# A change to a kernel

A Trainium2 kernel in raw Bass. Each change is traced through the code before it is run; then its result is given, and at the end why.

## The inputs

From the reference program:

~~~python
D_MODEL = 1024
BATCH = 1
SEQ = 256
DEPTH = 1
RET_WIDTH = D_MODEL
RET_HEADS = 8
RET_HEAD_DIM = RET_WIDTH // RET_HEADS
RET_CHUNK = 128
ROPE_BASE = 10000.0
LRU_WIDTH = D_MODEL
LRU_BLOCKS = 8
LRU_BLOCK_DIM = LRU_WIDTH // LRU_BLOCKS
LRU_C = 8.0
CONV_WIDTH = 4
MIX_WIDTH = RET_WIDTH + LRU_WIDTH
IN_SPLITS = (RET_WIDTH, 2 * RET_WIDTH, 3 * RET_WIDTH, 4 * RET_WIDTH, 4 * RET_WIDTH + LRU_WIDTH)
IN_WIDTH = 4 * RET_WIDTH + 2 * LRU_WIDTH
NORM_EPS = 1e-6
D_MIX = D_MODEL
HEAD_DIM = 64
ATTN_WIDTH = D_MIX // 2
CONV_WIDTH_2 = D_MIX // 4
POOL_WIDTH = D_MIX - ATTN_WIDTH - CONV_WIDTH_2
N_ATTN_HEADS = ATTN_WIDTH // HEAD_DIM
POOL_WINDOWS = (2, 4, 8, 16)
N_POOL_GROUPS = len(POOL_WINDOWS)
POOL_GROUP = POOL_WIDTH // N_POOL_GROUPS
CONV_K = 3
MOBA_BLOCK = 256
MOBA_TOP_K = 3
NUM_BUCKETS = 32
MAX_DISTANCE = 1024
D_FF = ((8 * D_MODEL // 3 + 255) // 256) * 256
IN_COLS = 3 * ATTN_WIDTH + 3 * CONV_WIDTH_2 + POOL_WIDTH
DEEPNORM_ALPHA = (2.0 * DEPTH) ** 0.25
def setup_inputs(seed=0):
    out = dict(first_inputs(seed))
    for name, value in second_inputs(seed + 1).items():
        if name != "x":
            out[name + "_2"] = value
    for name, value in third_inputs(seed + 2).items():
        if name != "x":
            out[name + "_3"] = value
    return out
def setup_inputs(seed=0):
    import zlib
    import numpy as np
    out = dict(_drawn_inputs(seed))
    spreads = {}
    factors = {'conv_b': 3.721,
     'gate_a_b': 8.0,
     'gate_x_b': 8.0,
     'mem_norm_3': 8.0,
     'ffn1_norm_3': 5.315,
     'xattn_norm_3': 8.0,
     'ffn2_norm_3': 5.523,
     'rwkv_w1_3': 8.0,
     'rwkv_w2_3': 8.0,
     'rwkv_a0_3': 6.872,
     'rwkv_k_k_3': 8.0,
     'rwkv_k_a_3': 5.341,
     'rwkv_ln_w_3': 6.423,
     'rwkv_ln_b_3': 8.0,
     'gmlp_v_norm_3': 33.467,
     'gmlp_b_s_3': 5.336}
    for name, (base, spread) in spreads.items():
        noise = np.random.default_rng([zlib.crc32(name.encode()), seed]).standard_normal(out[name].shape)
        drawn = base * np.exp(spread * noise) if base else spread * noise
        out[name] = __import__('jax').numpy.asarray(drawn.astype(out[name].dtype))
    for name, factor in factors.items():
        out[name] = (out[name] * factor).astype(out[name].dtype)
    return out
~~~

## The kernel

This version passes the check below. Parts that the changes do not touch are left out, as marked.

~~~python
import math
from contextlib import ExitStack
import numpy as np
import concourse.bass as bass
from concourse import mybir
F32 = mybir.dt.float32
ALU = mybir.AluOpType
ACT = mybir.ActivationFunctionType
AX = mybir.AxisListType
P = 128
T = 256
C = 1024
KB = C // P
# ... lines 14 to 18 left out
EPS = 1e-6
def plan():
# ... lines 21 to 28 stand in the diff
              ("l1_ffn1",) + ffn[1:], ("gm_u", 8, 0), ("gm_v", 8, 0), ("gm_out", 0, 8),
              ("l1_xq", 4, 0), ("l1_xo", 0, 4), ("l1_ffn2",) + ffn[1:]]
# ... lines 31 to 36 left out
PLAN = plan()
N_UNITS = -(-PLAN["end"][0] // UNITS) * UNITS
PARAMS = [("norm_in_g", 8), ("conv_w", 32), ("conv_b", 8), ("gate_a_b", 8), ("gate_x_b", 8),
          ("lru_lambda", 8), ("norm_out_g", 8),
          ("conv_w_2", 6), ("pool_scale_2", 2), ("ln1_g_2", 8), ("ln1_b_2", 8), ("ffn_conv_w_2", 132),
# ... lines 42 to 51 left out
def constants():
# ... lines 53 to 66 left out
    inv = (f(10000.0) ** (-np.arange(0, P, 2, dtype=f) / f(P))).astype(f)
    ang = np.arange(T, dtype=f)[None, :] * inv[:, None]
# ... lines 69 to 126 left out
    def step(self, ins):
        self.n += 1
        ins.then_inc(self.sem, 1)
        self.eng.wait_ge(self.sem, self.n)
# ... lines 131 to 133 left out
        self.S = Sems(nc, ctx)
# ... lines 135 to 140 left out
        self.xn = sb("xn", [P, KB, T])
# ... lines 142 to 148 left out
        self.work = [sb(f"work{i}", [P, KB, T]) for i in range(NWORK)]
# ... lines 150 to 153 left out
        self.pad = sb("pad", [P, KB, T + 4])
# ... lines 155 to 159 left out
    def p(self, name, j=0, n=1):
        return self.par[:, PCOL[name] + j:PCOL[name] + j + n]
    def c(self, name):
        a, b = CCOL[name]
        return self.con[:, a:b]
# ... lines 165 to 170 left out
    def wait_read(self, eng, q, j=None):
        v = q // BANKS + 1
        eng.wait_ge(self.S[f"bank_read{q % BANKS}"], v if j is None else j + v)
# ... lines 174 to 204 left out
def norm_units(c, pe, name, k):
    n0, q0 = PLAN[name]
# ... lines 207 to 209 left out
    pe.wait_ge(c.S["xn_ready"], 8 * NK[k] + 8)
# ... lines 211 to 248 left out
def rms_vector(c, dve, name, out):
    rms_recip(c, dve, NK[name])
    dve.wait_ge(c.S["xg_ready"], 8 * GAINED.index(name) + 8)
    for b in range(KB):
        c.nc.vector.tensor_tensor(out[:, b, :], c.xg[:, b, :], c.rstd[:, 0:T], ALU.mult)\
            .then_inc(c.S["xn_ready"], 1)
def rms_vector_gain(c, dve, k, gain, out, src):
    rms_recip(c, dve, k)
    for b in range(KB):
        c.nc.vector.scalar_tensor_tensor(out=out[:, b, :], in0=src[:, b, :], scalar=c.p(*gain(b)),
                                         in1=c.rstd[:, 0:T], op0=ALU.mult, op1=ALU.mult)\
            .then_inc(c.S["xn_ready"], 1)
def rescaled(c, dve, name, u, out):
    n0, q0 = PLAN[name]
# ... lines 263 to 271 left out
def add_residual(c, dve, name, n, scale, gain=None):
# ... lines 273 to 293 left out
    n0, q0 = PLAN[name]
# ... lines 295 to 323 left out
def swiglu_scalar(c, act, name, f):
    n0, q0 = PLAN[name]
    def body(i, j):
        if i == 0:
            c.wait_read(act, q0)
            src = c.t1[:, 0, :]
        else:
            c.wait_done(act, gu_unit(n0, i), j)
            src = c.bank(q0 + 2 * i)
# ... lines 333 to 340 left out
    n0, q0 = PLAN[name]
# ... lines 342 to 348 left out
        ch.step(c.nc.vector.scalar_tensor_tensor(out=c.t1[:, 0, :], in0=c.th[:, 0, :], scalar=1.0,
                                                 in1=c.t1[:, 0, :], op0=ALU.add, op1=ALU.mult))
# ... lines 351 to 369 left out
NORMS = ["b1_in", "b1_out", "mem", "l0_ffn1", "l0_mix", "l0_x", "l0_ffn2",
# ... lines 371 to 377 left out
def b1_scalar(c, act):
    S, nc, W = c.S, c.nc, c.work
# ... lines 380 to 383 left out
    n0, q0 = PLAN["b1_xlru"]
# ... lines 385 to 390 left out
    nc.scalar.activation(c.small[:, 8:16], c.small[:, 0:8], ACT.Exp, scale=-1.0).then_inc(S["b1_exp"], 1)
# ... lines 392 to 405 left out
    n0, q0 = PLAN["b1_q"]
# ... lines 407 to 413 left out
    n0, q0 = PLAN["b1_v"]
# ... lines 415 to 446 left out
def b1_tensor(c, pe):
    S, nc, W = c.S, c.nc, c.work
# ... lines 449 to 451 left out
        n0, q0 = PLAN["b1_xlru"]
        p_unit(c, pe, n0 + u, q0 + u, c.xn)
    n0, q0 = PLAN["b1_q"]
# ... lines 455 to 477 left out
    n0, q1 = PLAN["b1_v"]
# ... lines 479 to 525 left out
    n0, _ = PLAN["b1_out"]
    pe.wait_ge(S["b1_cen"], 4)
    pe.wait_ge(S["b1_var_read"], 4)
    for u in range(8):
        pe.wait_ge(S["b1_y"] if u < 4 else S["b1_y_lru"], u % 4 + 1)
        src = W[0] if u < 4 else W[7]
        d_unit(c, pe, n0 + u, lambda k: src[:, 2 * (u % 4) + k, :], u == 0, u == 7)
def b1_vector(c, dve, ch):
    S, nc, W = c.S, c.nc, c.work
# ... lines 535 to 537 left out
    v.memset(c.pad[:, :, 0:4], 0.0).then_inc(S["b1_pad"], 1)
# ... lines 539 to 560 left out
    ch.step(v.scalar_tensor_tensor(out=s[:, 40:48], in0=s[:, 40:48], scalar=2.0, in1=s[:, 16:24],
                                   op0=ALU.mult, op1=ALU.add))
# ... lines 563 to 568 left out
    def conv(b):
        _, q0 = PLAN["b1_xlru"]
# ... lines 571 to 573 left out
        for tap in range(1, 4):
# ... lines 575 to 580 left out
    def rotate(u):
        _, q0 = PLAN["b1_q"]
        dst = W[u // 4][:, 2 * (u % 4):2 * (u % 4) + 2, :].rearrange("p a b -> p (a b)")
# ... lines 584 to 589 left out
        v.tensor_tensor(dst, dst, c.t1[:, u % 2, :], ALU.add).then_inc(S["b1_rotated"], 1)
    def decay(n):
# ... lines 592 to 594 left out
        v.scalar_tensor_tensor(out=W[5][:, n, :], in0=tmp[:, 1, :], scalar=1.0, in1=W[5][:, n, :],
                               op0=ALU.add, op1=ALU.mult).then_inc(S["b1_ix"], 1)
        dve.wait_ge(S["b1_gate_ready"], 4 * n + 4)
        ch.step(v.scalar_tensor_tensor(out=W[6][:, n, :], in0=e1, scalar=1.0, in1=th,
                                       op0=ALU.add, op1=ALU.mult))
        ch.step(v.tensor_scalar(W[6][:, n, :], W[6][:, n, :], 1.0, None, ALU.add))
        v.scalar_tensor_tensor(out=W[7][:, n, :], in0=e2, scalar=1.0, in1=tf,
                               op0=ALU.add, op1=ALU.mult).then_inc(S["b1_gate_used"], 1)
# ... lines 603 to 617 left out
    def gate(u):
        dst = W[3 + u // 4][:, 2 * (u % 4):2 * (u % 4) + 2, :].rearrange("p a b -> p (a b)")
# ... lines 620 to 628 left out
        ch.step(v.scalar_tensor_tensor(out=W[0][sl], in0=W[0][sl], scalar=0.5, in1=W[9][sl],
                                       op0=ALU.mult, op1=ALU.mult))
# ... lines 631 to 645 left out
    for p in range(5):
# ... lines 647 to 658 left out
        if p < 4:
            dve.wait_ge(S["b1_mean"], p + 1)
            v.tensor_tensor(W[0][:, 2 * p:2 * p + 2, :].rearrange("p a b -> p (a b)"), c.t1[:, 0, :],
                            c.ps[:, 7, :], ALU.subtract).then_inc(S["b1_cen"], 1)
# ... lines 663 to 675 left out
    S, mm = c.S, c.nc.tensor.matmul
# ... lines 677 to 679 left out
        ins = mm(c.ps[:, 4, 0:T], c.c("mean_c"), c.h[:, b, :], start=b == 0, stop=b == KB - 1)
# ... lines 681 to 684 left out
        ins = mm(c.ps[:, 5, 0:T], c.c("mean_c"), c.sq[:, b, :], start=b == 0, stop=b == KB - 1)
# ... lines 686 to 688 left out
def ln_scalar(c, act, k):
    S = c.S
# ... lines 691 to 695 left out
    n0, q0 = PLAN[("mem_k", "mem_v")[k]]
    for u in range(4):
        c.wait_done(act, n0 + u)
        dst = c.work[8][:, 2 * u:2 * u + 2, :] if k == 0 else \
            token_view(c.work[9])[:, :, u * 256:u * 256 + 256]
        c.read(c.nc.scalar.activation(dst, c.bank(q0 + u).rearrange("p (m t) -> p m t", m=2), ACT.Copy), q0 + u)
def ln_vector(c, dve, k, n, gain, bias, ch):
    S, v = c.S, c.nc.vector
    for b in range(4):
        wait_bank(c, dve, ("b2_out", "b2_ffn")[k], n, b)
        v.scalar_tensor_tensor(
            out=c.h[:, 2 * b:2 * b + 2, :], in0=c.h[:, 2 * b:2 * b + 2, :], scalar=ALPHA,
            in1=c.ps[:, 4 + b, :].rearrange("p (m t) -> p m t", m=2), op0=ALU.mult, op1=ALU.add)\
# ... lines 709 to 711 left out
    for b in range(KB):
        v.tensor_tensor(c.h[:, b, :], c.h[:, b, :], c.ps[:, 4, 0:T], ALU.subtract)\
# ... lines 714 to 716 left out
    for b in range(KB):
        dve.wait_ge(S["ln_sq"], k + 1)
        ch.step(v.scalar_tensor_tensor(out=c.h[:, b, :], in0=c.h[:, b, :], scalar=c.p(gain, b),
                                       in1=c.rstd[:, 0:T], op0=ALU.mult, op1=ALU.mult))
        v.tensor_scalar(c.h[:, b, :], c.h[:, b, :], c.p(bias, b), None, ALU.add).then_inc(S["ln_out"], 1)
def b2_views(c):
    W = c.work
    class V:
# ... lines 725 to 727 left out
        cb, cc, cx, pin = (W[2][:, i:i + 2, :] for i in (0, 2, 4, 6))
        mix = W[3]
        logit = [W[6][:, 2 * i:2 * i + 2, :].rearrange("p a b -> p (a b)")[:, 0:384] for i in range(4)]
        pt = [W[8][:, 2 * i:2 * i + 2, :].rearrange("p a b -> p (a b)")[:, 0:384] for i in range(2)]
        sums = [W[5][:, 2 * i:2 * i + 2, :] for i in range(4)]
        pooled = W[1][:, 4:6, :]
# ... lines 734 to 740 stand in the diff
    pe.wait_ge(S["relb_loaded"], 16)
    pe.wait_ge(S["rstd_ready"], NK["b1_out"] + 1)
    mm(c.ps[0:8, 5, 0:384], c.relb[0:32, :], c.c("bucket_hot")[0:32, :], start=True, stop=True)\
        .then_inc(S["b2_bias_mm"], 1)
    for name in ("b2_k", "b2_v"):
        n0, q0 = PLAN[name]
        for u in range(2):
            p_unit(c, pe, n0 + u, q0 + u, c.h, token_major=name == "b2_v")
        if name == "b2_k":
            rms_tensor(c, pe, NK["mem"])
    pe.wait_ge(S["std_ready"], NK["mem"] + 1)
    _, qq = PLAN["b2_q"]
    pe.wait_ge(S["b2_bias_read"], 1)
    for s in range(11):
        if s < 8:
# ... lines 756 to 759 left out
            if s >= 2:
                pe.wait_ge(S["b2_logit"], s - 1)
# ... lines 762 to 769 stand in the diff
            pr = V.logit[hd % 4]
            pe.wait_ge(S["b2_prob"], hd + 1)
# ... lines 772 to 792 left out
    pe.wait_ge(S["b2_pooled"], 1)
    for b in range(2):
        ins = mm(c.ps[:, 5, b * T:b * T + T], c.wpool[:, b, :], V.pooled[:, b, :], start=True, stop=True)
    ins.then_inc(S["b2_pool_mm"], 1)
    n0, _ = PLAN["b2_out"]
    pe.wait_ge(S["b2_o_read"], 4)
    pe.wait_ge(S["b2_conv"], 1)
    pe.wait_ge(S["b2_pool"], 1)
    for u in range(4):
        d_unit(c, pe, n0 + u, lambda k: V.mix[:, 2 * u + k, :], u == 0, u == 3)
# ... lines 803 to 806 left out
def mem_unit(c, pe, u):
    n0, q0 = PLAN["mem_k" if u < 4 else "mem_v"]
    if u == 0:
        pe.wait_ge(c.S["xn_ready"], 8 * NK["mem"] + 8)
    p_unit(c, pe, n0 + u % 4, q0 + u % 4, c.work[7], token_major=u >= 4)
def b2_scalar(c, act):
    S, nc, V = c.S, c.nc, b2_views(c)
    act.wait_ge(S["mem_loaded"], 16)
    for b in range(4):
        squares(c, NK["mem"], b, c.work[7])
    n0, q0 = PLAN["b2_q"]
    for u in range(2, 6):
# ... lines 819 to 821 left out
        if u < 4:
            dst = (V.q if u < 2 else V.k)[:, 2 * (u % 2):2 * (u % 2) + 2, :]
            src = c.bank(q0 + u).rearrange("p (m t) -> p m t", m=2)
        else:
            dst = V.v[:, :, (u - 4) * 256:(u - 4) * 256 + 256]
            src = c.bank(q0 + u).rearrange("p (m n) -> p m n", m=2)
        c.read(nc.scalar.activation(dst, src, ACT.Copy), q0 + u)
    for s in range(11):
        if s < 8:
            act.wait_ge(S["b2_max"], s + 1)
            lg = V.logit[s % 4]
            nc.scalar.activation(lg[:, 0:P], lg[:, 0:P], ACT.Exp, bias=c.small[:, 2 * s:2 * s + 1],
# ... lines 834 to 842 stand in the diff
            hd = s - 2
# ... lines 844 to 847 left out
        if s >= 4 and s % 2 == 0:
            b = s // 2 - 2
            act.wait_ge(S["b2_o"], 2 * b + 2)
            nc.scalar.activation(V.mix[:, b, :], c.ps[:, 7, 256 * (b % 2):256 * (b % 2) + 256], ACT.Copy)\
                .then_inc(S["b2_o_read"], 1)
    ln_scalar(c, act, 0)
    n0, q0 = PLAN["b2_ffn"]
    def body(i, j):
        for g in range(2):
# ... lines 857 to 860 left out
            for m in range(2):
# ... lines 862 to 864 left out
                nc.scalar.activation(V.cv[2 * g + i % 2][:, m, :],
                                     c.bank(q)[:, m * T:m * T + T], ACT.Identity,
                                     scale=col("ffn_conv_w_2", 88 + blk), bias=col("ffn_conv_b_2", blk))\
                    .then_inc(S["b2_tap0"], 1)
        c.wait_read(act, q0 + 2 * i, j)
        nc.scalar.activation(c.th[:, i % 2, :], V.cv[i % 2].rearrange("p m t -> p (m t)"),
                             ACT.Tanh, scale=0.5).then_inc(S["b2_tanh"], 1)
    ffn_loop(act, body)
    ln_scalar(c, act, 1)
def b2_vector(c, dve, ch):
    S, nc, V = c.S, c.nc, b2_views(c)
    v = nc.vector
    for u in range(2):
        rescaled(c, dve, "b2_q", u, V.q[:, 2 * u:2 * u + 2, :])
    dve.wait_ge(S["b2_bias_mm"], 1)
    v.tensor_tensor(c.relg[0:8, :], c.ps[0:8, 5, 0:384], c.c("future")[0:8, :], ALU.add)\
        .then_inc(S["b2_bias_read"], 1)
    c.wait_read(dve, PLAN["b2_q"][1] + 1)
    rms_vector_gain(c, dve, NK["mem"], lambda b: ("mem_norm_3", b), c.work[7], c.work[7])
# ... lines 884 to 890 stand in the diff
            if s >= 4:
                dve.wait_ge(S["b2_turned"], s - 3)
            v.scalar_tensor_tensor(out=lg, in0=c.ps[:, 4 + s % 2, 0:384], scalar=0.125, in1=bias[:, s, :],
                                   op0=ALU.mult, op1=ALU.add).then_inc(S["b2_logit"], 1)
# ... lines 895 to 900 left out
        if s >= 1:
# ... lines 902 to 905 left out
            ch.step(v.tensor_scalar(lg[:, 0:P], lg[:, 0:P], m[:, 66:67], None, ALU.mult))
# ... lines 907 to 933 stand in the diff
                              ALU.mult)
        ch.step(ins) if b == 0 else ins.then_inc(S["b2_pool"], 1)
    ln_vector(c, dve, 0, PLAN["b2_out"][0] + 3, "ln1_g_2", "ln1_b_2", ch)
    n0, q0 = PLAN["b2_ffn"]
    def body(i, j):
        for g in range(2):
            q = q0 + 2 * i + g
            for tap in (1, 2):
                for m in range(2):
                    blk = 2 * i + m + (22 if g == 0 else 0)
                    k = PCOL["ffn_conv_w_2"] + 44 * (2 - tap) + blk
                    w = c.par[:, k:k + 1] if j is None else c.par[:, bass.ds(at(k, 4, j), 1)]
                    cv = V.cv[2 * g + i % 2][:, m, tap:T]
                    if tap == 1:
# ... lines 948 to 950 left out
                    ins = v.scalar_tensor_tensor(out=cv, in0=c.bank(q)[:, m * T:m * T + T - tap], scalar=w,
                                                 in1=cv, op0=ALU.mult, op1=ALU.add)
                    if g == 0 and tap == 2 and m == 1:
# ... lines 954 to 958 left out
        v.scalar_tensor_tensor(out=c.t1[:, i % 2, :], in0=c.th[:, i % 2, :], scalar=1.0,
                               in1=V.cv[i % 2].rearrange("p m t -> p (m t)"), op0=ALU.add, op1=ALU.mult)\
# ... lines 961 to 986 left out
def xattn_tensor(c, pe, i):
    S, nc, W, mm = c.S, c.nc, c.work, c.nc.tensor.matmul
    norm_units(c, pe, f"l{i}_xq", f"l{i}_x")
    n0, q0 = PLAN[f"l{i}_xq"]
    for u in range(2, 4):
        p_unit(c, pe, n0 + u, q0 + u, c.xn)
    if i == 0:
        for u in range(4):
            c.wait_read(pe, PLAN["mem_k"][1] + u)
# ... lines 996 to 1027 left out
    n0, _ = PLAN[f"l{i}_xo"]
# ... lines 1029 to 1031 left out
def xattn_scalar(c, act, i, r):
    S, nc, W = c.S, c.nc, c.work
    rms_scalar(c, act, NK[f"l{i}_x"], r)
    n0, q0 = PLAN[f"l{i}_xq"]
# ... lines 1036 to 1039 left out
    for s in range(7):
        if s < 4:
            act.wait_ge(S["x_max"], 4 * i + s + 1)
            for n in range(2):
                nc.scalar.activation(W[2][:, 2 * s + n, :], c.bank(q0 + s)[:, n * T:n * T + T], ACT.Exp,
                                     scale=1.0 / 16, bias=c.small[:, 4 * s + n:4 * s + n + 1],
# ... lines 1046 to 1062 left out
    S, W, v, m = c.S, c.work, c.nc.vector, c.small
# ... lines 1064 to 1066 left out
    _, q0 = PLAN[f"l{i}_xq"]
# ... lines 1068 to 1085 left out
    S, W, mm = c.S, c.work, c.nc.tensor.matmul
# ... lines 1087 to 1090 left out
    n0, q1 = PLAN["gm_v"]
# ... lines 1092 to 1105 left out
    n0, _ = PLAN["gm_out"]
# ... lines 1107 to 1110 left out
def gmlp_scalar(c, act, r):
    S, nc, W = c.S, c.nc, c.work
    rms_scalar(c, act, NK["l1_mix"], r)
    n1, q1 = PLAN["gm_u"]
    for u in range(8):
        dst = W[4 + u // 4][:, 2 * (u % 4):2 * (u % 4) + 2, :]
        if u < 2:
            c.wait_read(act, q1 + u)
            nc.scalar.activation(dst, dst, ACT.Gelu_apprx_tanh).then_inc(S["gm_u_first"], 1)
# ... lines 1120 to 1123 left out
    n0, q0 = PLAN["gm_v"]
    for u in range(8):
        c.wait_done(act, n0 + u)
        bank = c.bank(q0 + u).rearrange("p (m n) -> p m n", m=2)
        dst = [W[n][:, :, :].rearrange("p a b -> p (a b)")[:, u * 256:u * 256 + 256] for n in range(2)]
        nc.scalar.activation(dst[0], bank[:, 0, :], ACT.Gelu_apprx_tanh).then_inc(S["gm_v0"], 1)
# ... lines 1130 to 1137 left out
def gmlp_vector(c, dve, ch, gain):
    S, W, v, m = c.S, c.work, c.nc.vector, c.small
# ... lines 1140 to 1147 left out
    ch.step(v.tensor_reduce(m[:, 0:2], m[:, 16:32].rearrange("p (n u) -> p n u", n=2), AX.X, ALU.add))
    v.tensor_scalar(m[:, 2:4], m[:, 0:2], 1.0 / 2048, EPS, ALU.mult, ALU.add).then_inc(S["gm_ms"], 1)
# ... lines 1150 to 1156 left out
    for g in range(16):
# ... lines 1158 to 1163 left out
        v.scalar_tensor_tensor(out=sv.rearrange("p (n t) -> p n t", n=2),
# ... lines 1165 to 1168 left out
                               op0=ALU.mult, op1=ALU.add).then_inc(S["gm_sv_read"], 1)
# ... lines 1170 to 1173 left out
DECAY_SCALE = math.exp(-0.5)
def rw_views(c):
    W = c.work
    class V:
        bonus = c.pad[:, :, 0:T]
        vt, kt, bt = (token_view(w) for w in (c.sq, c.xn, W[3]))
        lora1 = c.table[:, :, 0:288]
        lora_wa = c.t1[:, :, :].rearrange("p a b -> p (a b)")
        lora_g = c.hid[:, :, :].rearrange("p a b -> p (a b)")
        lora_gt = c.th[:, :, :].rearrange("p a b -> p (a b)")[0:32, :]
# ... lines 1184 to 1189 stand in the diff
               c.t1[:, :, :].rearrange("p a b -> p (a b)").rearrange("p (i t) -> p i t", i=8)]
        sa = [c.std, c.rstd]
        state = c.hid[:, 0, :].rearrange("p (b i) -> p b i", b=8)
# ... lines 1193 to 1223 left out
def rw_tensor(c, pe):
    S, nc, W, V, mm = c.S, c.nc, c.work, rw_views(c), c.nc.tensor.matmul
    tr = nc.tensor.transpose
    rms_tensor(c, pe, NK["l0_mix"])
    for i, name in enumerate(("rw_r", "rw_k", "rw_v")):
        n0, q0 = PLAN[name]
        for u in range(4):
# ... lines 1231 to 1234 left out
            if i == 2 and u == 1:
                pe.wait_ge(S["rw_kk_sq"], 1)
                for b in range(KB):
                    ins = mm(c.ps[:, 4 + b // 2, (b % 2) * T:(b % 2) * T + T], c.c("sum_h"), c.xn[:, b, :],
# ... lines 1239 to 1251 left out
    for b in range(KB):
        o = slice(b * P, b * P + P)
        b0 = 4 * (1 - b % 2)
        if b > 1:
            pe.wait_ge(S["rw_z_read"], 3 * b - 3)
# ... lines 1257 to 1261 left out
    pe.wait_ge(S["rw_z_read"], 24)
    _, qv = PLAN["rw_v"]
# ... lines 1264 to 1270 stand in the diff
                ins = mm(c.ps[:, 4 + b // 2, (b % 2) * T:(b % 2) * T + T], c.c("sum_h"), W[6][:, b, :],
                         start=True, stop=True)
            ins.then_inc(S["rw_rk_sum"], 1)
        pe.wait_ge(S[ready[0]], ready[1])
        for g in range(4):
            if turn >= 4:
                pe.wait_ge(S["rw_turn_read"], turn - 3)
            for r in range(4):
                b, n = 4 * (g % 2) + r, g // 2
                ins = tr(c.ps[:, turn % 4, r * P:r * P + P], src[:, b, n * P:n * P + P], c.c("ident"))
# ... lines 1281 to 1288 stand in the diff
            pe.wait_ge(S["rw_x0_read"], 2)
# ... lines 1290 to 1293 left out
        for g in range(4):
            for r in range(4):
                _, e, b = rw_head(4 * g + r)
                rows = slice(64 * e, 64 * e + 64)
# ... lines 1298 to 1303 stand in the diff
                ins = tr(c.ps[:, 4 + g, r * P:r * P + P], V.low[:, 4 * g + r, :], c.c("ident"))
# ... lines 1305 to 1310 left out
        for l in range(1, 6):
            for g in range(4):
                pe.wait_ge(S["rw_inv"], vec_step(n, "x", l - 1, g))
                for r in range(4):
                    ins = mm(c.ps[:, 4 + g, r * P:r * P + P], V.low[:, 4 * g + r, :], V.inv[:, 4 * g + r, :],
                             start=True, stop=True)
                ins.then_inc(S["rw_inv_mm"], 1)
            for g in range(4):
# ... lines 1319 to 1323 left out
                if l < 5:
                    for r in range(4):
# ... lines 1326 to 1331 stand in the diff
                if j == 0:
# ... lines 1333 to 1344 left out
        for i in range(16):
            hd, e, b = rw_head(i)
            mm(c.ps[:, e, b * 64:b * 64 + 64], V.gk[:, i, :], V.vt[:, n, hd * 64:hd * 64 + 64],
               start=b == 0, stop=False, skip_group_check=True)
        for cc in range(2):
            ci = 2 * n + cc
            rows = slice(64 * cc, 64 * cc + 64)
# ... lines 1352 to 1356 left out
            def y_intra(hd):
                i = RW_PROBLEM[hd]
                return mm(c.ps[half(hd % 2), 4, cols(hd)], V.vt[rows, n, hd * 64:hd * 64 + 64],
# ... lines 1360 to 1363 left out
            def y_state(hd):
                e = hd % 2
                return mm(c.ps[half(e), 7 - 2 * e, cols(hd)], V.state[half(e), hd // 2, :],
                          W[7][half(e), hd // 2, tk], start=True, stop=True)
            def rhs(hd):
                e = hd % 2
                return mm(c.ps[rows, e, cols(hd)], W[0][half(e), hd // 2, tk], V.state[half(e), hd // 2, :],
                          start=False, stop=True, skip_group_check=True)
            def solve(hd):
                e = hd % 2
                return mm(c.ps[rows, 2 + e, cols(hd)], V.inv[rows, RW_PROBLEM[hd], rows],
                          V.x0[rows, e, cols(hd)], start=True, stop=True)
            def s_kv(hd):
                return mm(c.ps[half(hd % 2), 6, cols(hd)], V.kt[rows, n, hd * 64:hd * 64 + 64],
                          V.vt[rows, n, hd * 64:hd * 64 + 64], start=hd < 2, stop=False, skip_group_check=True)
            def s_sa(hd):
                return mm(c.ps[half(hd % 2), 6, cols(hd)], V.bt[rows, n, hd * 64:hd * 64 + 64],
# ... lines 1381 to 1388 left out
            if cc:
                pe.wait_ge(S["rw_x0_read"], ci)
            for b in range(8):
                other = 2 * b + 1 - cc
# ... lines 1393 to 1398 left out
            for b in range(8):
                y_state(2 * b + cc)
# ... lines 1401 to 1406 left out
            if ci < 3:
                for b in range(8):
                    s_kv(2 * b + cc)
# ... lines 1410 to 1419 left out
    pe.wait_ge(S["rw_x0_read"], 4)
# ... lines 1421 to 1433 stand in the diff
        pe.wait_ge(S["rw_out"], u + 1)
        d_unit(c, pe, n0 + u, lambda k: W[7][:, 2 * u + k, :], u == 0, u == 3)
def rw_scalar(c, act, r):
    S, nc, W, V = c.S, c.nc, c.work, rw_views(c)
    A = nc.scalar.activation
    rms_scalar(c, act, NK["l0_mix"], r)
    for i, name in enumerate(("rw_r", "rw_k", "rw_v")):
        n0, q0 = PLAN[name]
        dst = (W[7], W[1], W[2])[i]
        for u in range(4):
# ... lines 1444 to 1447 left out
            c.read(A(dst[:, 2 * u:2 * u + 2, :], c.bank(q0 + u).rearrange("p (m t) -> p m t", m=2),
                     ACT.Copy), q0 + u)
            if i == 2 and u == 0:
                act.wait_ge(S["rw_kk"], 8)
                A(c.xn[:, :, :], W[0][:, :, :], ACT.Square).then_inc(S["rw_kk_sq"], 1)
            if i == 2 and u == 2:
                act.wait_ge(S["rw_kk_sum"], 1)
                for g in range(4):
                    A(c.xn[:, 2 * g:2 * g + 2, :], c.ps[:, 4 + g, :].rearrange("p (m t) -> p m t", m=2),
                      ACT.Sqrt).then_inc(S["rw_norm"], 1)
    act.wait_ge(S["rw_lora_mm"], 1)
    A(c.sq[0:64, 0, :], c.ps[0:64, 4, 0:T], ACT.Tanh).then_inc(S["rw_lora_act"], 1)
    A(c.sq[64:128, 0, :], c.ps[64:128, 4, 0:T], ACT.Copy).then_inc(S["rw_lora_act"], 1)
    A(c.sq[:, 3, :], c.ps[:, 5, 0:T], ACT.Tanh, scale=0.5).then_inc(S["rw_lora_g"], 1)
    A(c.sq[0:32, 4, :], c.ps[0:32, 6, 0:T], ACT.Tanh, scale=0.5).then_inc(S["rw_lora_g"], 1)
    for b in range(KB):
        b0 = 4 * (1 - b % 2)
        act.wait_ge(S["rw_z_mm"], b + 1)
        A(W[3][:, b, :], c.ps[:, b0, 0:T], ACT.Sigmoid, bias=c.p("rwkv_w0_3", b)).then_inc(S["rw_z_read"], 1)
        A(W[4][:, b, :], c.ps[:, b0 + 1, 0:T], ACT.Sigmoid, bias=c.p("rwkv_a0_3", b)).then_inc(S["rw_z_read"], 1)
        A(W[5][:, b, :], c.ps[:, b0 + 2, 0:T], ACT.Copy).then_inc(S["rw_z_read"], 1)
    for turn in range(12):
# ... lines 1470 to 1489 stand in the diff
        for cc in range(2):
            ci = 2 * n + cc
            rows = slice(64 * cc, 64 * cc + 64)
            act.wait_ge(S["rw_x0"], ci + 1)
            A(V.x0[rows, :, :], c.ps[rows, 0:2, :], ACT.Copy).then_inc(S["rw_x0_read"], 1)
            act.wait_ge(S["rw_sa"], ci + 1)
            for e in range(2):
                A(V.sa[e][rows, :], c.ps[rows, 2 + e, :], ACT.Copy, scale=-1.0).then_inc(S["rw_sa_read"], 1)
            act.wait_ge(S["rw_y"], ci + 1)
            A(W[7][:, :, ci * 64:ci * 64 + 64], c.ps[:, 4, :].rearrange("p (b t) -> p b t", b=8), ACT.Copy)\
                .then_inc(S["rw_y_read"], 1)
# ... lines 1501 to 1508 stand in the diff
    S, W, V, v = c.S, c.work, rw_views(c), c.nc.vector
    def mix(i, m, b):
        v.scalar_tensor_tensor(out=W[1 + i][:, b, :], in0=W[0][:, b, :],
                               scalar=c.p("rwkv_mu_3", 8 * m + b), in1=c.xn[:, b, :],
                               op0=ALU.mult, op1=ALU.add).then_inc(S["rw_mix"], 1)
    rms_recip(c, dve, NK["l0_mix"])
    dve.wait_ge(S["xg_ready"], 8 * GAINED.index("l0_mix") + 8)
    for b in range(KB):
        v.tensor_tensor(c.xn[:, b, :], c.xg[:, b, :], c.rstd[:, 0:T], ALU.mult).then_inc(S["xn_ready"], 1)
        dve.wait_ge(S["xn_ready"], 8 * NK["l0_mix"] + b + 1)
        ch.step(v.tensor_scalar(W[0][:, b, 0:1], c.xn[:, b, 0:1], -1.0, None, ALU.mult))
        ch.step(v.tensor_tensor(W[0][:, b, 1:T], c.xn[:, b, 0:T - 1], c.xn[:, b, 1:T], ALU.subtract))
        mix(0, 0, b)
    for i, m in ((1, 2), (2, 3), (3, 1), (4, 4), (5, 5)):
        for b in range(KB):
            mix(i, m, b)
# ... lines 1525 to 1531 left out
    for g in range(4):
        sl = (slice(None), slice(2 * g, 2 * g + 2), slice(None))
        dve.wait_ge(S["rw_norm"], g + 1)
        ch.step(v.tensor_scalar(c.xn[sl], c.xn[sl], 1e-12, None, ALU.max))
        ch.step(v.reciprocal(c.xn[sl], c.xn[sl]))
        ch.step(v.tensor_tensor(W[0][sl], W[0][sl], c.xn[sl], ALU.mult))
    dve.wait_ge(S["rw_lora_g"], 2)
    v.tensor_scalar(c.sq[:, 1, :], c.sq[:, 3, :], 1.0, 0.5, ALU.add, ALU.mult).then_inc(S["rw_lora_act"], 1)
    v.tensor_scalar(c.sq[0:32, 2, :], c.sq[0:32, 4, :], 1.0, 0.5, ALU.add, ALU.mult)\
# ... lines 1541 to 1544 left out
    for b in range(KB):
        dve.wait_ge(S["rw_z_read"], 3 * b + 2)
        ch.step(v.tensor_tensor_scan(c.xn[:, b, :], c.c("reset"), W[3][:, b, :], 0.0, ALU.mult, ALU.add))
        ins = v.tensor_tensor(W[3][:, b, :], c.xn[:, b, :], W[3][:, b, :], ALU.subtract)
# ... lines 1549 to 1552 left out
        ch.step(v.tensor_scalar(W[6][:, b, :], W[4][:, b, :], -1.0, c.p("rwkv_k_a_3", b), ALU.add, ALU.mult))
        ch.step(v.scalar_tensor_tensor(out=W[1][:, b, :], in0=W[6][:, b, :], scalar=1.0,
                                       in1=W[1][:, b, :], op0=ALU.add, op1=ALU.mult))
        ch.step(v.tensor_tensor(W[4][:, b, :], W[4][:, b, :], W[0][:, b, :], ALU.mult))
        v.scalar_tensor_tensor(out=W[6][:, b, :], in0=W[7][:, b, :], scalar=c.p("rwkv_r_k_3", b),
# ... lines 1558 to 1572 stand in the diff
    dve.wait_ge(S["rw_rk_sum"], 1)
    for g in range(4):
        v.tensor_tensor(V.bonus[:, 2 * g:2 * g + 2, :], c.ps[:, 4 + g, :].rearrange("p (m t) -> p m t", m=2),
                        W[2][:, 2 * g:2 * g + 2, :], ALU.mult).then_inc(S["rw_bonus"], 1)
    def four(name):
        return c.c(name).rearrange("p (a t) -> p a t", a=1).to_broadcast([P, 4, P])
# ... lines 1579 to 1585 stand in the diff
        for g in range(4):
            dve.wait_ge(S["rw_inv_mm"], pe_step(n, "z", 0, g))
            v.tensor_tensor(rw_z4(V, g), bank(4 + g), four("level1"), ALU.mult).then_inc(S["rw_inv"], 1)
        for g in range(4):
            dve.wait_ge(S["rw_inv"], vec_step(n, "z", 0, g))
            v.tensor_tensor(V.inv[:, 4 * g:4 * g + 4, :], four("ident"), rw_z4(V, g), ALU.subtract)\
                .then_inc(S["rw_inv"], 1)
        for g in range(4):
            dve.wait_ge(S["rw_inv_mm"], pe_step(n, "zt", 0, g))
            v.tensor_tensor(V.invt[:, 4 * g:4 * g + 4, :], four("ident"), bank(g), ALU.subtract)\
                .then_inc(S["rw_inv"], 1)
        for l in range(1, 6):
# ... lines 1598 to 1601 left out
            for g in range(4):
                q4, x4 = V.inv[:, 4 * g:4 * g + 4, :], V.invt[:, 4 * g:4 * g + 4, :]
                dve.wait_ge(S["rw_inv_mm"], pe_step(n, "q", l, g))
                v.tensor_tensor(q4, q4, bank(g), ALU.subtract).then_inc(S["rw_inv"], 1)
                if l < 5:
                    dve.wait_ge(S["rw_inv_mm"], pe_step(n, "x", l, g))
                    v.tensor_tensor(x4, x4, bank(4 + g), ALU.subtract).then_inc(S["rw_inv"], 1)
        dve.wait_ge(S["rw_inv_mm"], pe_step(n, "q", 5, 3))
        for j, (mask, dst) in enumerate((("before", None), ("upto", None), ("upto", None))):
            for g in range(4):
                dve.wait_ge(S["rw_mat_mm"], 12 * n + 4 * j + g + 1)
                dst = (V.gk[:, 4 * g:4 * g + 4, :], V.rb[:, 4 * g:4 * g + 4, :], rw_z4(V, g))[j]
                v.tensor_tensor(dst, bank((4 + g) if j == 1 else g), four(mask), ALU.mult)\
                    .then_inc(S["rw_mat"], 1)
        for cc in range(2):
            ci = 2 * n + cc
            if ci < 3:
                dve.wait_ge(S["rw_s"], ci + 1)
                end = V.pend[:, :, ci:ci + 1].to_broadcast([P, 8, 64])
                ch.step(v.tensor_tensor(V.state, V.state, c.ps[:, 6, :].rearrange("p (b i) -> p b i", b=8),
                                        ALU.add))
                v.tensor_tensor(V.state, V.state, end, ALU.mult).then_inc(S["rw_state"], 1)
                dve.wait_ge(S["rw_state"], ci + 1)
            dve.wait_ge(S["rw_y_read"], ci + 1)
            for e in range(2):
                half = slice(64 * e, 64 * e + 64)
# ... lines 1628 to 1642 stand in the diff
            ch.step(v.scalar_tensor_tensor(out=W[7][:, b, :], in0=W[7][:, b, :], scalar=c.p("rwkv_ln_w_3", b),
                                           in1=W[2][:, b, :], op0=ALU.mult, op1=ALU.mult))
            ch.step(v.scalar_tensor_tensor(out=W[7][:, b, :], in0=W[7][:, b, :], scalar=c.p("rwkv_ln_b_3", b),
                                           in1=V.bonus[:, b, :], op0=ALU.add, op1=ALU.add))
# ... lines 1647 to 1692 left out
def build(nc, x, params, consts, late_consts, stream, decay, gates, rel_bias, w_pool, bias_rows, mem, lora1,
          lora_wa, lora_g, spatial, spatial_b, out):
    with ExitStack() as ctx:
        c = Ctx(nc, ctx, None)
        S = c.S
        block = ctx.enter_context(nc.Block())
        @block.sync
        def _(sp):
            sp.dma_start(c.h[:, :, :], x).then_inc(S["x_loaded"], 16)
            sp.dma_start(c.par[:, :], params).then_inc(S["par_loaded"], 16)
            for s in range(UNITS):
                sp.dma_start(c.ring[:, s, :], stream[s]).then_inc(S[f"unit_loaded{s}"], 16)
            with sp.Fori(1, N_UNITS // UNITS) as r:
                for s in range(UNITS):
                    unit = sp.snap(r * UNITS + s)
# ... lines 1708 to 1716 stand in the diff
            act.dma_start(c.con[:, N_COMMON:consts.shape[1]], consts[:, N_COMMON:]).then_inc(S["con_loaded"], 16)
            act.dma_start(c.table[:, :, :], decay).then_inc(S["decay_loaded"], 16)
# ... lines 1719 to 1735 left out
        def _(pool):
# ... lines 1737 to 1739 left out
            pool.dma_start(c.work[7][:, :, :], mem).then_inc(S["mem_loaded"], 16)
# ... lines 1741 to 1750 left out
            pool.wait_ge(S["b2_pooled"], 1)
            pool.dma_start(c.con[:, N_COMMON:N_COMMON + N_LATE], late_consts).then_inc(S["late_loaded"], 16)
            V = rw_views(c)
            pool.wait_ge(S["h_ready"], HR["l0_ffn1"])
            pool.dma_start(V.lora1, lora1).then_inc(S["lora_loaded"], 16)
# ... lines 1756 to 1761 stand in the diff
                           spatial_b.rearrange("(a n) -> a n", a=1).to_broadcast([P, 2048]))\
                .then_inc(S["gm_loaded"], 16)
# ... lines 1764 to 1766 left out
def p_units(w):
    n = w.shape[1] // 256
    return [u for u in w.reshape(KB, P, n, 256).transpose(2, 1, 0, 3).reshape(n, P, UNIT)]
def d_units(w):
    n = w.shape[0] // 256
    return [u for u in w.reshape(n, 2, P, C).transpose(0, 2, 1, 3).reshape(n, P, UNIT)]
def ffn_units(w_in, w_out, gate_first=True):
    g, u, d = p_units(w_in[:, :FF]), p_units(w_in[:, FF:]), d_units(w_out)
# ... lines 1775 to 1781 left out
def kernel(**inputs):
# ... lines 1783 to 1787 left out
    units = []
    for i in (4, 0, 1, 2, 3, 5):
# ... lines 1790 to 1796 stand in the diff
        units += ffn_units(a["ffn1_w_in_3"][i], a["ffn1_w_out_3"][i])
        if i == 0:
            units += p_units(a["rwkv_w_rkv_3"][0]) + d_units(a["rwkv_w_o_3"][0])
        else:
            uv = a["gmlp_w_uv_3"][0]
            units += p_units(uv) + d_units(a["gmlp_w_o_3"][0])
        units += p_units(a["xattn_wq_3"][i]) + d_units(a["xattn_wo_3"][i])
        units += ffn_units(a["ffn2_w_in_3"][i], a["ffn2_w_out_3"][i])
    while len(units) < N_UNITS:
        units.append(np.zeros((P, UNIT), np.float32))
    arrays = {"stream": np.stack(units)}
# ... lines 1808 to 1840 left out
~~~

## The check

Each version is built for the chip and then run in the instruction-level simulator with its race detector on. The run must end, and the outputs must be finite and agree with the reference within bounds. A version can fail by a data race, a semaphore race, a deadlock, NaN or inf, wrong values, a read of memory that it has not written, or a refusal by the build. The simulator fills memory that was never written with NaN and refuses most reads of bytes that still belong to an earlier tile.

## Change 1, to the kernel above

~~~diff
--- before.py
+++ after.py
@@ -21,8 +21,8 @@
     ffn = ("ffn", 2 * FFI, FFI)
     stages = [("b1_xlru", 4, 0), ("b1_q", 4, 0), ("b1_k", 4, 0), ("b1_v", 4, 0), ("b1_gret", 4, 0),
               ("b1_glru", 4, 0), ("b1_out", 0, 8),
-              ("b2_q", 2, 0), ("b2_k", 2, 0), ("b2_v", 2, 0), ("b2_cb", 1, 0), ("b2_cc", 1, 0),
-              ("b2_cx", 1, 0), ("b2_pin", 1, 0), ("b2_out", 0, 4), ("mem_k", 4, 0),
+              ("b2_q", 2, 0), ("b2_k", 2, 0), ("b2_v", 2, 0), ("b2_pin", 1, 0), ("b2_cc", 1, 0),
+              ("b2_cx", 1, 0), ("b2_cb", 1, 0), ("b2_out", 0, 4), ("mem_k", 4, 0),
               ("b2_ffn",) + ffn[1:], ("mem_v", 4, 0), ("l0_ffn1",) + ffn[1:],
               ("rw_r", 4, 0), ("rw_k", 4, 0), ("rw_v", 4, 0), ("rw_out", 0, 4),
               ("l0_xq", 4, 0), ("l0_xo", 0, 4), ("l0_ffn2",) + ffn[1:],
@@ -734,7 +734,7 @@
         conv = W[1][:, 6:8, :]
         cv = [W[4][:, 2 * i:2 * i + 2, :] for i in range(4)]
     return V
-B2_UNITS = ["b2_cb", "b2_cc", "b2_cx", "b2_pin"]
+B2_UNITS = {1: "b2_pin", 2: "b2_cc", 4: "b2_cx", 6: "b2_cb"}
 def b2_tensor(c, pe):
     S, nc, V, mm = c.S, c.nc, b2_views(c), c.nc.tensor.matmul
     norm_units(c, pe, "b2_q", "b1_out")
@@ -762,8 +762,8 @@
             mm(c.ps[:, 4 + s % 2, 0:P], V.q[e:e + 64, b, 0:P], V.k[e:e + 64, b, 0:P], start=True, stop=True)
             mm(c.ps[:, 4 + s % 2, P:P + T], V.q[e:e + 64, b, P:T], V.k[e:e + 64, b, :],
                start=True, stop=True).then_inc(S["b2_scores"], 1)
-        if 1 <= s < 5:
-            n0, q0 = PLAN[B2_UNITS[s - 1]]
+        if s in B2_UNITS:
+            n0, q0 = PLAN[B2_UNITS[s]]
             p_unit(c, pe, n0, q0, c.h)
         if 2 <= s < 10:
             hd = s - 2
@@ -834,9 +834,9 @@
                                  accum_out=c.small[:, 32 + 2 * s:33 + 2 * s]).then_inc(S["b2_exp"], 1)
             nc.scalar.activation(lg[:, P:384], lg[:, P:384], ACT.Exp, bias=c.small[:, 2 * s + 1:2 * s + 2],
                                  accum_out=c.small[:, 33 + 2 * s:34 + 2 * s]).then_inc(S["b2_exp"], 1)
-        if 1 <= s < 5:
-            n, q = PLAN[B2_UNITS[s - 1]]
-            dst = (V.cb, V.cc, V.cx, V.pin)[s - 1]
+        if s in B2_UNITS:
+            n, q = PLAN[B2_UNITS[s]]
+            dst = {1: V.pin, 2: V.cc, 4: V.cx, 6: V.cb}[s]
             c.wait_done(act, n)
             c.read(nc.scalar.activation(dst, c.bank(q).rearrange("p (m t) -> p m t", m=2), ACT.Copy), q)
         if 2 <= s < 10:
@@ -884,7 +884,47 @@
     bias = c.table
     dve.wait_ge(S["bias_loaded"], 32)
     m = c.small
+    def moving_sum(i):
+        sh, src = 2 ** i, V.sums[i - 1] if i else V.pin
+        if i == 0:
+            c.wait_read(dve, PLAN["b2_pin"][1])
+        ch.step(v.tensor_copy(V.sums[i][:, :, 0:sh], src[:, :, 0:sh]))
+        ch.step(v.tensor_tensor(V.sums[i][:, :, sh:T], src[:, :, sh:T], src[:, :, 0:T - sh], ALU.add))
+    def pool_mixer():
+        inv = c.c("pool_inv").rearrange("p (m t) -> p m t", m=2)
+        for i in range(4):
+            e = 64 * (i % 2)
+            ch.step(v.tensor_tensor(V.pooled[e:e + 64, i // 2, :], V.sums[i][e:e + 64, i // 2, :],
+                                    inv[e:e + 64, i // 2, :], ALU.mult))
+        v.tensor_tensor(V.pooled, V.pooled, V.pin, ALU.subtract).then_inc(S["b2_pooled"], 1)
+    def conv_mixer(b):
+        if b == 0:
+            c.wait_read(dve, PLAN["b2_cc"][1])
+            c.wait_read(dve, PLAN["b2_cx"][1])
+            ch.step(v.tensor_tensor(c.pad[:, 0:2, 3:3 + T], V.cc, V.cx, ALU.mult))
+        ch.step(v.tensor_scalar(V.conv[:, b, :], c.pad[:, b, 1:1 + T], c.p("conv_w_2", b), None, ALU.mult))
+        for tap in (1, 2):
+            ch.step(v.scalar_tensor_tensor(out=V.conv[:, b, :], in0=c.pad[:, b, 1 + tap:1 + tap + T],
+                                           scalar=c.p("conv_w_2", 2 * tap + b), in1=V.conv[:, b, :],
+                                           op0=ALU.mult, op1=ALU.add))
+    def conv_out():
+        c.wait_read(dve, PLAN["b2_cb"][1])
+        v.tensor_tensor(V.mix[:, 4:6, :], V.conv, V.cb, ALU.mult).then_inc(S["b2_conv"], 1)
     for s in range(9):
+        if s == 3:
+            moving_sum(0)
+            moving_sum(1)
+        if s == 4:
+            moving_sum(2)
+            moving_sum(3)
+        if s == 5:
+            pool_mixer()
+        if s == 6:
+            conv_mixer(0)
+        if s == 7:
+            conv_mixer(1)
+        if s == 8:
+            conv_out()
         if s < 8:
             lg = V.logit[s % 4]
             dve.wait_ge(S["b2_scores"], s + 1)
@@ -907,27 +947,6 @@
             v.tensor_scalar(lg[:, P:384], lg[:, P:384], m[:, 67:68], None, ALU.mult)\
                 .then_inc(S["b2_prob"], 1)
             dve.wait_ge(S["b2_prob"], hd + 1)
-    for name in B2_UNITS:
-        c.wait_read(dve, PLAN[name][1])
-    ch.step(v.tensor_tensor(c.pad[:, 0:2, 3:3 + T], V.cc, V.cx, ALU.mult))
-    for b in range(2):
-        ch.step(v.tensor_scalar(V.conv[:, b, :], c.pad[:, b, 1:1 + T], c.p("conv_w_2", b), None, ALU.mult))
-        for tap in (1, 2):
-            ch.step(v.scalar_tensor_tensor(out=V.conv[:, b, :], in0=c.pad[:, b, 1 + tap:1 + tap + T],
-                                           scalar=c.p("conv_w_2", 2 * tap + b), in1=V.conv[:, b, :],
-                                           op0=ALU.mult, op1=ALU.add))
-    v.tensor_tensor(V.mix[:, 4:6, :], V.conv, V.cb, ALU.mult).then_inc(S["b2_conv"], 1)
-    src = V.pin
-    for i, sh in enumerate((1, 2, 4, 8)):
-        ch.step(v.tensor_copy(V.sums[i][:, :, 0:sh], src[:, :, 0:sh]))
-        ch.step(v.tensor_tensor(V.sums[i][:, :, sh:T], src[:, :, sh:T], src[:, :, 0:T - sh], ALU.add))
-        src = V.sums[i]
-    inv = c.c("pool_inv").rearrange("p (m t) -> p m t", m=2)
-    for i in range(4):
-        e = 64 * (i % 2)
-        ch.step(v.tensor_tensor(V.pooled[e:e + 64, i // 2, :], V.sums[i][e:e + 64, i // 2, :],
-                                inv[e:e + 64, i // 2, :], ALU.mult))
-    v.tensor_tensor(V.pooled, V.pooled, V.pin, ALU.subtract).then_inc(S["b2_pooled"], 1)
     dve.wait_ge(S["b2_pool_mm"], 1)
     for b in range(2):
         ins = v.tensor_scalar(V.mix[:, 6 + b, :], c.ps[:, 5, b * T:b * T + T], c.p("pool_scale_2", b), None,
@@ -1184,6 +1203,7 @@
         low = W[2][:, :, :].rearrange("p a b -> p (a b)").rearrange("p (i t) -> p i t", i=16)
         inv = W[6][:, :, :].rearrange("p a b -> p (a b)").rearrange("p (i t) -> p i t", i=16)
         tab = c.table[:, :, :].rearrange("p a b -> p (a b)")
+        grow = tab[:, 0:2048].rearrange("p (a b) -> p a b", a=KB)
         invt = tab[:, 0:2048].rearrange("p (i t) -> p i t", i=16)
         x0 = tab[:, 2048:3072].rearrange("p (h n) -> p h n", h=2)
         zed = [c.th[:, :, :].rearrange("p a b -> p (a b)").rearrange("p (i t) -> p i t", i=8),
@@ -1264,7 +1284,7 @@
     for u in range(4):
         c.wait_read(pe, qv + u)
     turn = 0
-    for src, ready in ((W[2], ("rw_z_read", 24)), (W[1], ("rw_kt_ready", 1)), (W[4], ("rw_tilde", 2))):
+    for src, ready in ((W[2], ("rw_z_read", 24)), (W[4], ("rw_tilde", 2)), (W[1], ("rw_pool", 1))):
         if turn == 4:
             for b in range(KB):
                 pe.wait_ge(S["rw_rk"], b + 1)
@@ -1281,8 +1301,7 @@
             ins.then_inc(S["rw_turned"], 1)
             turn += 1
     pe.wait_ge(S["rw_turn_read"], 12)
-    pe.wait_ge(S["rw_tilde"], 4)
-    pe.wait_ge(S["rw_bonus"], 4)
+    pe.wait_ge(S["rw_tilde"], 3)
     for n in range(2):
         tok = slice(n * P, n * P + P)
         if n:
@@ -1298,6 +1317,7 @@
                 ins = mm(c.ps[:, g, r * P:r * P + P], W[0][rows, b, tok], W[4][rows, b, tok],
                          start=True, stop=True)
             ins.then_inc(S["rw_low_mm"], 1)
+        pe.wait_ge(S["rw_bonus"], 4)
         for g in range(4):
             pe.wait_ge(S["rw_low"], 4 * n + g + 1)
             for r in range(4):
@@ -1326,6 +1346,7 @@
                         ins = mm(c.ps[:, 4 + g, r * P:r * P + P], rw_z(V, 4 * g + r),
                                  V.invt[:, 4 * g + r, :], start=True, stop=True)
                     ins.then_inc(S["rw_inv_mm"], 1)
+        pe.wait_ge(S["rw_pool"], 2)
         for j, (x, y) in enumerate(((1, 0), (4, 7), (1, 7))):
             for g in range(4):
                 bank = (4 + g) if j == 1 else g
@@ -1421,13 +1442,15 @@
     for b in range(KB):
         ins = mm(c.ps[:, b // 2, (b % 2) * T:(b % 2) * T + T], c.c("mean_h"), W[7][:, b, :],
                  start=True, stop=True)
-    ins.then_inc(S["rw_mean"], 1)
+        if b % 2:
+            ins.then_inc(S["rw_mean"], 1)
     pe.wait_ge(S["rw_y_read"], 4)
     for b in range(KB):
         pe.wait_ge(S["rw_cen_sq"], b // 2 + 1)
         ins = mm(c.ps[:, 4 + b // 2, (b % 2) * T:(b % 2) * T + T], c.c("mean_h"), W[6][:, b, :],
                  start=True, stop=True)
-    ins.then_inc(S["rw_var"], 1)
+        if b % 2:
+            ins.then_inc(S["rw_var"], 1)
     n0, _ = PLAN["rw_out"]
     pe.wait_ge(S["rw_gn_std"], 4)
     for u in range(4):
@@ -1470,20 +1493,20 @@
         if turn == 4:
             act.wait_ge(S["rw_before"], 1)
             A(W[3][:, :, :], W[3][:, :, :], ACT.Exp, scale=-DECAY_SCALE).then_inc(S["rw_exp"], 1)
+            A(V.grow, c.xn[:, :, :], ACT.Exp, scale=DECAY_SCALE).then_inc(S["rw_exp"], 1)
             act.wait_ge(S["rw_rk_sum"], 1)
             A(W[6][:, :, :], c.xn[:, :, :], ACT.Exp, scale=-DECAY_SCALE).then_inc(S["rw_exp"], 1)
-            act.wait_ge(S["rw_tilde"], 1)
-            A(W[3][:, :, :], c.xn[:, :, :], ACT.Exp, scale=DECAY_SCALE).then_inc(S["rw_exp"], 1)
         n, h = turn // 2 % 2, turn % 2
-        dst = (V.vt, V.kt, V.bt)[turn // 4]
+        dst = (V.vt, V.bt, V.kt)[turn // 4]
         act.wait_ge(S["rw_turned"], turn + 1)
         if turn == 4:
+            act.wait_ge(S["rw_tilde"], 2)
+        if turn == 8:
             act.wait_ge(S["rw_exp"], 3)
-        if turn == 8:
-            act.wait_ge(S["rw_tilde"], 4)
         A(dst[:, n, h * 512:h * 512 + 512], c.ps[:, turn % 4, :], ACT.Copy).then_inc(S["rw_turn_read"], 1)
     for n in range(2):
         for g in range(4):
+            act.wait_ge(S["rw_bonus"], g + 1)
             act.wait_ge(S["rw_low_mm"], 4 * n + g + 1)
             A(V.low[:, 4 * g:4 * g + 4, :], c.ps[:, g, :].rearrange("p (r t) -> p r t", r=4), ACT.Copy)\
                 .then_inc(S["rw_low"], 1)
@@ -1501,8 +1524,8 @@
     for g in range(4):
         act.wait_ge(S["rw_cen"], g + 1)
         A(W[6][:, 2 * g:2 * g + 2, :], W[7][:, 2 * g:2 * g + 2, :], ACT.Square).then_inc(S["rw_cen_sq"], 1)
-    act.wait_ge(S["rw_var"], 1)
     for g in range(4):
+        act.wait_ge(S["rw_var"], g + 1)
         A(W[2][:, 2 * g:2 * g + 2, :], c.ps[:, 4 + g, :].rearrange("p (m t) -> p m t", m=2), ACT.Sqrt,
           bias=c.eps[:, 2:3]).then_inc(S["rw_gn_std"], 1)
 def rw_vector(c, dve, ch, gain):
@@ -1558,15 +1581,11 @@
                                in1=W[1][:, b, :], op0=ALU.mult, op1=ALU.mult).then_inc(S["rw_rk"], 1)
     dve.wait_ge(S["rw_exp"], 1)
     v.tensor_tensor(W[0][:, :, :], W[0][:, :, :], W[3][:, :, :], ALU.mult).then_inc(S["rw_tilde"], 1)
+    dve.wait_ge(S["rw_exp"], 2)
+    v.tensor_tensor(W[4][:, :, :], W[4][:, :, :], V.grow, ALU.mult).then_inc(S["rw_tilde"], 1)
+    v.memset(V.state, 0.0).then_inc(S["rw_tilde"], 1)
     dve.wait_ge(S["rw_exp"], 3)
-    v.tensor_tensor(W[1][:, :, :], W[1][:, :, :], W[3][:, :, :], ALU.mult).then_inc(S["rw_kt_ready"], 1)
-    dve.wait_ge(S["rw_kt_ready"], 1)
-    v.tensor_tensor(W[4][:, :, :], W[4][:, :, :], W[3][:, :, :], ALU.mult).then_inc(S["rw_tilde"], 1)
-    dve.wait_ge(S["rw_exp"], 2)
     ch.step(v.tensor_copy(V.pend, W[6][:, :, CHUNK - 1:T:CHUNK]))
-    v.tensor_tensor(W[7][:, :, :], W[7][:, :, :], W[6][:, :, :], ALU.mult).then_inc(S["rw_tilde"], 1)
-    dve.wait_ge(S["rw_tilde"], 3)
-    v.memset(V.state, 0.0).then_inc(S["rw_tilde"], 1)
     _, qv = PLAN["rw_v"]
     for u in range(4):
         c.wait_read(dve, qv + u)
@@ -1579,7 +1598,8 @@
     def bank(g):
         return c.ps[:, g, :].rearrange("p (r t) -> p r t", r=4)
     dve.wait_ge(S["rw_turn_read"], 12)
-    dve.wait_ge(S["rw_tilde"], 4)
+    dve.wait_ge(S["rw_tilde"], 3)
+    dve.wait_ge(S["rw_pool"], 2)
     for n in range(2):
         if n:
             dve.wait_ge(S["rw_y"], 2)
@@ -1628,15 +1648,15 @@
                 y = W[7][half, :, ci * 64:ci * 64 + 64]
                 v.tensor_tensor(y, y, c.ps[half, 7 - 2 * e, :].rearrange("p (b t) -> p b t", b=8), ALU.add)\
                     .then_inc(S["rw_y_add"], 1)
-    dve.wait_ge(S["rw_mean"], 1)
     dve.wait_ge(S["rw_y_add"], 8)
     for g in range(4):
+        dve.wait_ge(S["rw_mean"], g + 1)
         y = W[7][:, 2 * g:2 * g + 2, :]
         v.tensor_tensor(y, y, c.ps[:, g, :].rearrange("p (m t) -> p m t", m=2), ALU.subtract)\
             .then_inc(S["rw_cen"], 1)
-    dve.wait_ge(S["rw_cen_sq"], 1)
     for g in range(4):
         sl = (slice(None), slice(2 * g, 2 * g + 2), slice(None))
+        dve.wait_ge(S["rw_cen_sq"], g + 1)
         dve.wait_ge(S["rw_gn_std"], g + 1)
         ch.step(v.reciprocal(W[2][sl], W[2][sl]))
         for b in (2 * g, 2 * g + 1):
@@ -1708,9 +1728,10 @@
                     sp.wait_ge(S[f"unit_done{s}"], r)
                     sp.dma_start(c.ring[:, s, :], stream[bass.ds(unit, 1)].rearrange("a p n -> (a p) n"))\
                         .then_inc(S[f"unit_loaded{s}"], 16)
-            sp.wait_ge(S["xn_ready"], 8 * len(NORMS))
-            sp.dma_start(out, c.h[:, :, :]).then_inc(S["out_stored"], 16)
-            sp.wait_ge(S["out_stored"], 16)
+            for i in range(2):
+                sp.wait_ge(S["xn_ready"], 8 * len(NORMS) - 4 + 4 * i)
+                sp.dma_start(out[:, 4 * i:4 * i + 4, :], c.h[:, 4 * i:4 * i + 4, :]).then_inc(S["out_stored"], 16)
+            sp.wait_ge(S["out_stored"], 32)
         @block.scalar
         def _(act):
             act.dma_start(c.con[:, 0:N_COMMON], consts[:, 0:N_COMMON]).then_inc(S["common_loaded"], 16)
@@ -1756,6 +1777,13 @@
             pool.dma_start(V.lora_wa, lora_wa).then_inc(S["lora_loaded"], 16)
             pool.dma_start(V.lora_g, lora_g[0:P, :]).then_inc(S["lora_loaded"], 16)
             pool.dma_start(V.lora_gt, lora_g[P:160, :]).then_inc(S["lora_loaded"], 16)
+            W = c.work
+            pool.wait_ge(S["rw_rk"], 8)
+            pool.wait_ge(S["rw_exp"], 2)
+            nc.gpsimd.tensor_tensor(W[1][:, :, :], W[1][:, :, :], V.grow, ALU.mult).then_inc(S["rw_pool"], 1)
+            pool.wait_ge(S["rw_exp"], 3)
+            nc.gpsimd.tensor_tensor(W[7][:, :, :], W[7][:, :, :], W[6][:, :, :], ALU.mult)\
+                .then_inc(S["rw_pool"], 1)
             pool.wait_ge(S["h_ready"], HR["l0_xo"])
             pool.dma_start(c.work[2][:, :, :], spatial).then_inc(S["gm_loaded"], 16)
             pool.dma_start(c.work[3][:, :, :].rearrange("p a b -> p (a b)"),
@@ -1790,7 +1818,8 @@
         units += p_units(cut[i])
     units += d_units(a["w_out"])
     w2 = a["w_in_2"][0]
-    units += p_units(w2) + d_units(a["w_out_2"][0])
+    mixers = p_units(w2)
+    units += mixers[:6] + [mixers[9], mixers[7], mixers[8], mixers[6]] + d_units(a["w_out_2"][0])
     mem_units = p_units(a["mem_w_kv_3"])
     units += mem_units[:4] + ffn_units(a["w_up_2"][0], a["w_down_2"][0], False) + mem_units[4:]
     for i in range(2):
~~~

### Trace

1. Hunks in order.
   - `plan`: unit order becomes pin, cc, cx, cb.
   - `B2_UNITS`: a dict, trips 1, 2, 4, 6, for PE and ACT.
   - `b2_vector`: mixers move into the head loop (W[1], W[2], W[3], W[5], pad).
   - `rw_views`: `grow` over `table`.
   - `rw_tensor`: transpose order, waits on `rw_tilde`, `rw_bonus`, `rw_pool`, and counted `rw_mean`/`rw_var`.
   - `rw_scalar`: exps, token copies, waits.
   - `rw_vector`: two products leave for GpSimd; waits per g.
   - sync: output in two DMAs.
   - GpSimd: two products.
   - `kernel`: stream order.

2. Stream against plan. `p_units(w2)` gives 10 units; the old plan made 6, 7, 8, 9 cb, cc, cx, pin. The new list `mixers[:6] + [mixers[9], mixers[7], mixers[8], mixers[6]]` is pin, cc, cx, cb, the same as `plan`, and PE consumes them in that order at s = 1, 2, 4, 6. ACT's `{1: V.pin, 2: V.cc, 4: V.cx, 6: V.cb}` agrees. Units and destinations match.

3. Can the head loop deadlock? DVE s=3 waits for pin: ACT reads it at its s=1, needing `b2_max` 2 (DVE s=1) and PE's s=1. DVE s=6 waits for cx: ACT s=4 needs `b2_max` 5 and PE s=4, whose p_unit stands before PE's wait `b2_prob` 3 and needs `b2_logit` 3. DVE s=8 waits for cb: ACT s=6 needs `b2_max` 7, from DVE s=6; PE s=6 needs `b2_logit` 5 and, for trip 5, `b2_prob` 4 from DVE s=4. ACT's `b2_o` wait in trip 6 stands after the cb copy. Every printed wait points to an earlier DVE trip.

4. What did the removed tail order? `b2_pooled` used to follow every logit; now it fires at DVE s=5. PE then writes bank 5 for the pool product, while DVE reads bank 5 for logit s=7. Does anything else order them? PE waits `pe.wait_ge(S["b2_prob"], hd + 1)` up to 8 at its s=9, and prob 8 is issued by DVE after logit 7 and on that same head's values. That line keeps the two apart.

5. `b2_pooled` also releases the `late_consts` DMA over `con` from N_COMMON, now while heads 5 to 7 run. `pool_inv` reads are stepped before the last subtraction. `bucket_hot` was read before `b2_bias_mm` and `future` by DVE before the loop. Printed later uses include `ident` and `mean_c`, which are also read after the late load, so they must be outside the overwritten range or in the late set; `mean_c` has no reader in the loop. The list splitting common from late is left out, and so is the operand of the loop's transpose. No printed reader is hit.

6. Buffers of the moved mixers: sums W[5], pooled W[1][4:6], conv W[1][6:8], mix W[3][4:6], pad. logit is W[6], pt W[8], mem W[7], cv W[4]. The rows giving q, k, v are left out. v cannot lie under pooled or conv unless the earlier version also wrote them beside the last head's PE reads; q and k are not settled by that. Each moving sum is stepped, `conv_mixer` steps before `conv_out`, and `pool_mixer` uses equal start partitions (0 or 64) for all operands. pin, cc, cx and cb each have a `wait_read` before first use.

7. `grow` is `tab[:, 0:2048]`. It lies over `lora1`, read by PE before `rw_lora_mm`, on which ACT has waited. It also lies under `invt`, which DVE writes after `dve.wait_ge(S["rw_pool"], 2)`, so GpSimd's read is finished, and after its own `rw_tilde` 3. `x0` starts at 2048. Clear on both sides.

8. ACT at turn 4: exp 1 into W[3], exp 2 into grow, then `rw_rk_sum`, then exp 3 into W[6]. PE gives `rw_rk_sum` at the head of the second source, before it waits `rw_tilde` 2; that needs only exp 2. No cycle there. W[6] is rewritten after PE's sum over it.

9. Token copies. Source order W[2], W[4], W[1] pairs with `(V.vt, V.bt, V.kt)`. bt lies in W[3]: ACT waits `rw_tilde` 2, after DVE's W[0] product read W[3]. kt lies in xn: ACT waits `rw_exp` 3, after both of its reads of xn. Should exp 3 still be unfinished at turns 4 to 7, nothing there touches xn.

10. GpSimd. W[1] is multiplied after `rw_rk` 8, the last DVE reads of W[1] and W[7], and `rw_exp` 2. W[7] by W[6] follows `rw_exp` 3. All operands are SBUF; the Trainium skill's PSUM page bars GpSimd from PSUM, and none is named. Elementwise work keeps each core on its own partitions, and the second product does not read the first. PE waits `rw_pool` 1 for W[1], and 2 before the products of W[7]. DVE reads W[6] for pend, a read beside a read; V.inv overwrites W[6] after `rw_pool` 2.

11. `rw_tilde` now counts W[0], W[4], state: three. The memset of `hid[:, 0]` follows `rw_exp` 1 and 2, thus ACT's reads after all z products, so `lora_g` is spent. PE and DVE wait for 3; no printed wait for 4 or for `rw_kt_ready` stays.

12. `low` lies in W[2], which DVE's bonus reads. ACT's group g covers elements 512g to 512g+511, blocks 2g and 2g+1, exactly bonus group g; `act.wait_ge(S["rw_bonus"], g + 1)` stands before it. PE's transposes of W[2] ended before `rw_turn_read` 12. Low products use banks 0 to 3; banks 4 to 7 are first written after `rw_bonus` 4. Ordered.

13. Group norm. `rw_mean` reaches 1 after b=1, which ends bank 0; DVE reads bank g while PE fills g+1, and rewrites only W[7] blocks 2g, 2g+1, already streamed. The TensorE page has matmuls complete in program order, so a count of g+1 covers both. `rw_var` does the same for banks 4 to 7. DVE's final writes to W[7] wait `rw_cen_sq` g+1. PE's `d_unit` waits `rw_gn_std` 4, so ACT has left those banks.

14. Output. i=0 waits 8·len−4, four blocks of the last norm; i=1 waits all. The DMA reads blocks 0 to 3 while DVE writes 4 to 7. Both share `out_stored`, but the only wait is for 32, the full sum, as the DMA page requires. The final call is left out; the old wait already took `xn_ready` as its marker.

15. No fault follows from the printed lines. The riskiest new access is GpSimd reading `grow` under `invt`, closed by `dve.wait_ge(S["rw_pool"], 2)`; residual doubt lies in the unprinted places of q and k and in the constant split. The forecast is that the version passes.

Verdict before the run: it passes the check (chance of passing: 83 in 100).

### Result

The version passed the check.

## Why change 1 passed

A near version failed with a data race:

~~~text
RaceCondition: Single-core race (core 0)
WRITE(sb_work2) without proper synchronization with prior op READ(sb_work2) which is DVE instruction #681, but this WRITE is only synchronized with DVE instructions through #679.
Prior Instruction I-7944 : DVE TensorTensor wait:S[rw_rk_sum]>=1 out=[dt.float32@sb_pad_set:[[2080, 128], [260, 2], [1, 256]]] in=[dt.float32@ps_set+2048:[[4096, 128], [1, 512]], dt.float32@sb_work2_set:[[2048, 128], [1, 512]]] op=AluOpType.mult  update:S[rw_bonus]++1
[cut]
~~~

From that version to this one:

~~~diff
--- before.py
+++ after.py
@@ -1507,4 +1507,5 @@
     for n in range(2):
         for g in range(4):
+            act.wait_ge(S["rw_bonus"], g + 1)
             act.wait_ge(S["rw_low_mm"], 4 * n + g + 1)
             A(V.low[:, 4 * g:4 * g + 4, :], c.ps[:, g, :].rearrange("p (r t) -> p r t", r=4), ACT.Copy)\
~~~

The riskiest place is `V.low`, which lies in `W[2]` while DVE still reads `W[2]` for the bonus. In the kernel before the change, PE passed `pe.wait_ge(S["rw_bonus"], 4)` before the low products, so ACT's wait on `rw_low_mm` also covered the bonus reads.

The change moves PE's wait behind the low products, and `rw_tilde` reaches 3 at DVE's state memset, issued before the bonus. So `rw_low_mm` no longer covers those reads. ACT's copy is kept behind them by `act.wait_ge(S["rw_bonus"], g + 1)`. Group g of `V.low` covers elements 512g to 512g+511, the same as `W[2][:, 2 * g:2 * g + 2, :]`.

The near version lacks only that line. Its message names the prior read: a DVE TensorTensor taking PSUM at element offset 2048 (bank 4) and the first 512 elements of `sb_work2`, writing `sb_pad` and updating `rw_bonus`. That is the bonus of g = 0. The write is synchronized with DVE only through #679, not #681. The writer's own instruction is cut from the message, but the one added line holds back ACT's `V.low` copies, and with it the version passes; the copy of g = 0 writes exactly those 512 elements.

The deciding rule, from the code and the message: an overwrite on one engine needs a wait covering another engine's last read.

On a chip. No chip run of this version is shown, and a pass in the simulator leaves that open.

The trace in hindsight. The forecast was right. Step 12 decided it: it matched group g of `V.low` with blocks 2g and 2g+1 and named the ACT wait that the near version lacks. The last step called `grow` under `invt` the riskiest access; the near version's run shows the `W[2]` overlap as a real hazard, while removing the `grow` wait was not run.



Steps 5 and 6 rested on left-out lines: the split of the constants, and the places of q, k and v, where v was argued from the earlier version. Step 3 passed over ACT's `b2_o` wait in trip 4, which precedes the cb copy of trip 6. The pass settles these doubts for the simulator, as it does the output marker of step 14.

To carry over. When a wait is moved later on one engine, list every other engine that relied on it through that engine's semaphore. For each buffer reused under another name, check that the overwriting engine still has a wait covering the last read.
